# A change to a kernel

A Trainium2 kernel in raw Bass. Each change is traced through the code before it is run; then its result is given, and at the end why.

## The inputs

From the reference program:

~~~python
D_MODEL = 1024
BATCH = 1
SEQ = 512
DEPTH = 1
GRID_W = 64
CTX_LEN = 256
D_FF = 2816
MACARON_WEIGHT = 0.5
S5_WIDTH = 512
S5_GROUP = 16
S5_GROUPS = S5_WIDTH // S5_GROUP
S5_STATE = 64
GLA_HEADS = 4
GLA_DK = 64
GLA_DV = 128
GLA_KEY = GLA_HEADS * GLA_DK
GLA_VAL = GLA_HEADS * GLA_DV
GLA_GATE_RANK = 16
GLA_GATE_NORM = 16.0
GLA_CHUNK = 64
N_DIR = 2
N_BRANCH = 2
N_MOD = 9
RMS_EPS = 1e-6
D_IN = S5_WIDTH + 2 * GLA_KEY + 2 * GLA_VAL + N_DIR * GLA_GATE_RANK + N_BRANCH * D_MODEL
kernel_name = 'hybrid_s5_gla_macaron_dit_layer'
f32 = jnp.float32
~~~

The reference program's inputs, by name, type and shape:

~~~text
x: float32 [1, 512, 1024]
c: float32 [1, 1024]
ctx: float32 [1, 256, 1024]
c_ctx: float32 [1024]
ada_w: float32 [1, 1024, 9216]
ada_b: float32 [1, 9216]
ffn1_norm: float32 [1, 1024]
ffn1_w_gate: float32 [1, 1024, 2816]
ffn1_w_up: float32 [1, 1024, 2816]
ffn1_w_down: float32 [1, 2816, 1024]
mix_norm: float32 [1, 1024]
w_in: float32 [1, 1024, 4128]
s5_lambda_re: float32 [1, 2, 32, 64]
s5_lambda_im: float32 [1, 2, 32, 64]
s5_log_dt: float32 [1, 2, 32]
s5_b_re: float32 [1, 2, 32, 64, 16]
s5_b_im: float32 [1, 2, 32, 64, 16]
s5_c_re: float32 [1, 2, 32, 16, 64]
s5_c_im: float32 [1, 2, 32, 16, 64]
s5_d: float32 [1, 512]
s5_glu_w: float32 [1, 512, 512]
s5_glu_b: float32 [1, 512]
s5_out: float32 [1, 512, 1024]
gla_gate_up: float32 [1, 2, 16, 256]
gla_gate_b: float32 [1, 2, 256]
gla_norm: float32 [1, 512]
gla_out: float32 [1, 512, 1024]
w_o: float32 [1, 1024, 1024]
ffn2_norm: float32 [1, 1024]
ffn2_w_gate: float32 [1, 1024, 2816]
ffn2_w_up: float32 [1, 1024, 2816]
ffn2_w_down: float32 [1, 2816, 1024]
final_norm: float32 [1024]
~~~

## The kernel

This version passes the check below. Parts that the changes do not touch are left out, as marked.

~~~python
from contextlib import ExitStack
import math
import numpy as np
import concourse.bass as bass
from concourse import mybir
F32 = mybir.dt.float32
F32R = mybir.dt.float32r
I32 = mybir.dt.int32
ALU = mybir.AluOpType
ACT = mybir.ActivationFunctionType
AX = mybir.AxisListType
P = 128
# ... lines 13 to 18 left out
G, GC, SP5 = 32, 16, 64
W5 = G * GC
NDIR = 2
DG = NDIR * G
CH = 8
NCH = NT // CH
LCH = NL // CH
# ... lines 26 to 68 left out
BATCHES = G // 8
# ... lines 70 to 85 left out
ADA_START = 2
ADA_RING0, ADA_RING = 6, 2
ADA_EARLY = 4
ADA_MIX = 7
ADA_BOTH = 5
def ada_vecs(g):
    return 2 if g < ADA_BOTH else 1
def ada_added(g, k):
    return sum(KD * ada_vecs(q) for q in range(ADA_START, g)) + k * ada_vecs(g)
FOLDS = 2
FOLD_BLOCKS = 2 * FOLDS
FOLD_ROWS = P // FOLD_BLOCKS
def fold_width(g):
    return D if ada_vecs(g) == 2 else D // 2
def folds_made(g):
# ... lines 101 to 106 stand in the diff
    return ADA_START if nth == 0 else None if nth == 1 else ADA_START + nth - 1
UNIT, JOB = {}, {}
def _number(table, parts):
    n = 0
    for name, count in parts:
        table[name] = n
        n += count
    table["end"] = n
_number(UNIT, [("ffn1", FFN_UNITS - 2), ("q0", 1), ("q1", 1), ("glr", 1), ("k", 2), ("v", 4), ("u", 4), ("r", 4),
               ("gb", 8), ("ga", 8), ("mb", 4), ("glu", 2), ("ma", 4), ("wo", 8), ("ffn2", FFN_UNITS)])
GLA_ORDER = [("ket", 0, 1), ("sc", 0, 1), ("u", 1, 1), ("kv", 0, 2), ("u", 2, 1), ("z", 2, 1),
             ("ket", 1, 1), ("sc", 1, 1), ("u", 3, 1), ("kv", 1, 2), ("z", 3, 1), ("u", 4, 1), ("r", 0, 1), ("out", 1, 4),
             ("ket", 2, 1), ("sc", 2, 1), ("u", 5, 1), ("kv", 2, 2), ("r", 1, 1),
             ("ket", 3, 1), ("sc", 3, 1), ("u", 6, 1), ("kv", 3, 2), ("u", 7, 1), ("r", 2, 1), ("out", 3, 4)]
GLA_JOBS = sum(count for _, _, count in GLA_ORDER)
# ... lines 122 to 199 left out
        return JOB["wo_b"] + n - UNIT["wo"] - 4
    v = n - (UNIT["q0"] - 4)
    if 0 <= v < 2:
        tail = PARTS1[-1]
        return Seg(JOB["ffn1"] + tail.jobs, tail.tiles, tail.side, tail.late).gu(2 + v)
    if 2 <= v < 4:
        return JOB["norm1"] - KD + 4 * (v - 2) + 3
    raise ValueError(n)
TWO_PI = 2 * math.pi
PI_1 = 6.28125
PI_2 = float(np.float32(np.round((TWO_PI - PI_1) * 2**20) / 2**20))
PI_3 = float(np.float32(TWO_PI - PI_1 - PI_2))
ROUND = 12582912.0
PI_MAX = 3.1415925
# ... lines 214 to 220 stand in the diff
    base = (nc.sbuf_base + 63) // 64 * 64
    top = [base]
    def place(name, shape, dt, at=None):
        size = int(np.prod(shape[1:])) * 4
        off = top[0] if at is None else at
        t = nc.alloc_sbuf_tensor_at(name, shape, dt, offset=off)
        if at is None:
            top[0] += (size + 63) // 64 * 64
        assert off + size <= nc.sbuf_usable_end, (name, off + size)
        return t
    KB = 1024
    w_raw = place("w_raw", [P, SLOTS, 1024], F32)
    w_hi_at = top[0]
    w_hi = place("w_hi", [P, SLOTS, 1024], F32R)
# ... lines 235 to 238 left out
    h_lo = place("h_lo", [P, KD, NT], F32R)
    x_at = top[0]
    x = place("x", [P, KD, NT], F32)
    ident = place("ident", [P, P], F32)
    ones = place("ones", [P, P], F32)
    vt = place("vt", [P, P], F32)
    mod = place("mod", [P, NADA, 2], F32)
    amul = place("amul", [P, 3, KD, 2], F32)
    cs = place("cs", [P, KD, 2], F32)
    fold_ones = place("fold_ones", [P, FOLD_BLOCKS], F32)
    eps = place("eps", [P, 1], F32)
    halfpi = place("halfpi", [P, 1], F32)
    sgn = place("sgn", [P, 1], F32)
    nsgn = place("nsgn", [P, 1], F32)
# ... lines 253 to 259 stand in the diff
    scratch_at = top[0]
    act_hi = place("act_hi", [P, SEG, NT], F32R)
    act_lo = place("act_lo", [P, SEG, NT], F32R)
    silu = place("silu", [P, 2, NT], F32)
    fold_at = top[0]
    gu = place("gu", [P, 2, NT], F32)
    fold_sb = place("fold_sb", [P, D], F32, at=fold_at)
    ssq = place("ssq", [P, NT], F32)
    rstd_w = place("rstd_w", [P, NT // P, P], F32)
    s5_at = top[0] - 2 * NT * 4
    ada_at = (nc.sbuf_usable_end - 4 * (ADA_RING + 2) * D) // 64 * 64
    ada_w = place("ada_w", [P, ADA_RING, D], F32, at=ada_at)
    ada_acc = place("ada_acc", [P, 2, D], F32, at=ada_at + 4 * ADA_RING * D)
    vecs = place("vecs", [P, P], F32, at=ada_at + 4 * ADA_RING * D)
    m = [scratch_at]
# ... lines 275 to 283 left out
    u_t = mix("u_t", [P, 4, CH, NCH])
    m[0] = u_at + 4 * G * CH * GC
    ut_at = m[0]
    ut = mix("ut", [P, G, NCH])
# ... lines 288 to 320 left out
    hb = place("hb", [P, LCH, G], F32, at=v_at)
    y_tok = place("y_tok", [LCH, CH, W5], F32, at=u_at)
# ... lines 323 to 339 left out
    squares = place("squares", [P, 6, D], F32, at=scratch_at)
    scaled = place("scaled", [P, KD, NT], F32, at=scratch_at)
    ada_row = place("ada_row", [2, 2, D], F32, at=ada_at + 4 * ADA_RING * D)
    assert scratch_at + 32 * KB <= s5_at
    def first_tile(g, k):
        if g:
            return (ada_hi, ada_lo)[k // ADA_EARLY][:, k % ADA_EARLY, :]
        return ada_w0[:, k, :] if k < ADA_RING0 else ada_last[:, k - ADA_RING0, :]
    s5p = [s5_at]
    def prep(name, shape):
        t = place(name, shape, F32, at=s5p[0])
        s5p[0] += (int(np.prod(shape[1:])) * 4 + 63) // 64 * 64
        assert s5p[0] <= ada_at, name
        return t
    bm = prep("bm", [P, NDIR, 8, GC])
# ... lines 355 to 361 stand in the diff
    coef = prep("coef", [P, 2, DG])
    bb = prep("bb", [P, NDIR, 8, GC])
    bbs = prep("bbs", [P, NDIR, 8, GC])
    cm = prep("cm", [P, NDIR, 8, GC])
    cms = prep("cms", [P, NDIR, 8, GC])
    s5t_at = s5p[0]
    bp = prep("bp", [P, 4, CH, GC])
    cp = prep("cp", [P, 2, 4, 9, GC])
    ptmp = prep("ptmp", [P, 4, 9, GC])
    bt_sb = prep("bt_sb", [P, 4, P])
    s5t = place("s5t", [P, 16, DG], F32, at=s5t_at)
    lam_in = place("lam_in", [DG, 2, P], F32, at=s5t_at + 4 * KB)
    out_sb = place("out_sb", [P, 4, D], F32, at=h_at)
    xg = place("xg", [P, KD, NL], F32, at=h_at + 16 * KB)
    st_at = s5_at + 2 * NT * 4
# ... lines 377 to 396 left out
    def lat(j):
        return ps[:, 2 * (j % 4), :]
# ... lines 399 to 455 left out
    with ExitStack() as es:
# ... lines 457 to 459 left out
        slot_read = [sem(f"slot_read{s}") for s in range(4)]
# ... lines 461 to 472 left out
        consts = sem("consts")
        small_in = sem("small_in")
# ... lines 475 to 520 left out
        bp_ok = sem("bp_ok")
        c_out = [sem("c_out0"), sem("c_out1")]
        b_out = sem("b_out")
        k_ok = sem("k_ok")
# ... lines 525 to 583 left out
            eng.wait_ge(job_done, j + 1)
        def product_done(eng, q, i):
            eng.wait_ge(product_ok, NPROD * q + i + 1)
        def block_consumed(eng, b):
            kind, n, i = BLOCKS[b]
            if kind == "group":
                product_done(eng, n, i)
            else:
                is_done(eng, down_job(n, 2 * i + 1))
        def block_free(eng, b):
            if b < 2 * SLOTS:
                is_done(eng, down_job(0, 0) - KD + 2 * (b // 2) + 1)
            else:
                block_consumed(eng, b - 2 * SLOTS)
        def raw_here(eng, n):
# ... lines 599 to 606 stand in the diff
            before = KD * g + k - ADA_RING
            return ada_added(before // KD, before % KD + 1)
        @block.sync
        def _(sp):
            def unit(n, src, view):
                s = n % 4 if isinstance(n, int) else None
                sp.wait_ge(w_split, n + 1)
                sp.dma_start(view, src).then_inc(w_here[s], 16)
            def raw(s, k, c):
                return w_raw[:, s, 0:k * c].rearrange("p (k c) -> p k c", k=k)
            def ada_tile(g, k, first=False):
                s = k % ADA_RING
                if not first:
                    sp.wait_ge(acc_ok, ada_slot_free(g, k))
                sp.dma_start(ada_w[:, s, :], ada_src(g, k)).then_inc(ada_here[s], 16)
# ... lines 622 to 632 left out
            def s5_batch(i):
                sp.wait_ge(s5_in_used, i + 1)
                gs = bass.ds(i * 8, 8)
                for d in range(NDIR):
                    for q, name in enumerate(("s5_b_re", "s5_b_im")):
                        src = a[name][0, d, gs].rearrange("g p c -> p g c")
                        sp.dma_start(bm[64 * q:64 * q + 64, d, :, :], src).then_inc(s5_in, 16)
                        sp.dma_start(bms[64 - 64 * q:128 - 64 * q, d, :, :], src).then_inc(s5_in, 16)
# ... lines 641 to 643 left out
            def ffn(first, pre, parts, with_ada):
# ... lines 645 to 647 left out
                def seg(part, i):
# ... lines 649 to 654 left out
                    for v in range(2 * tiles):
# ... lines 656 to 659 left out
                        sp.dma_start(raw(s, KD, P), gu_src[v % 2][:, :, bass.ds(i * (SEG * P) + (f0 + v // 2) * P, P)])\
# ... lines 661 to 667 left out
                    for v in range(part.downs):
# ... lines 669 to 674 left out
                        sp.dma_start(raw(s, tiles, c), wd_src[:, bass.ds(i * SEG + f0, tiles), c * v:c * v + c])\
                            .then_inc(w_here[s], 16)
                for part in parts:
                    for i in range(part.reps):
                        seg(part, i)
            ffn(UNIT["ffn1"], "ffn1", PARTS1, True)
            w_in = a["w_in"][0].rearrange("(k p) c -> p k c", p=P)
            def tall(n, count, c0, c=P):
                for q in range(count):
                    unit(n + q, w_in[:, :, c0 + q * P:c0 + q * P + c], raw((n + q) % 4, KD, c))
            def load_gate(t):
                g, s = (gate_a, gate_a_in) if t < KD else (gate_b, gate_b_in)
                sp.dma_start(g[:, t % KD, :], g_scr[:, t, :]).then_inc(s[t % KD], 16)
            def half_unit(n, src, q):
                unit(n, src[:, :, 256 * q:256 * q + 256], raw(n % 4, 4, 256))
            def y_matrices(b):
                if b >= 3:
# ... lines 692 to 698 stand in the diff
                sp.dma_start(stream2[b % 3][:, 2, :, :].rearrange("p g (t c) -> p g t c", c=GC),
                             c_scr[:, G + g0:G + g0 + 4, 0:8, :]).then_inc(st_here[b % 3], 16)
            tall(UNIT["q0"], 2, C_Q)
            tall(UNIT["glr"], 1, C_G, 2 * RANK)
            tall(UNIT["k"], 2, C_K)
            tall(UNIT["v"], 3, C_V)
            sp.wait_ge(xn_ok, 2 * KD)
            sp.dma_start(x_scr, x[:, :, 0:NL]).then_inc(x_spilled, 16)
            tall(UNIT["v"] + 3, 1, C_V + 3 * P)
            tall(UNIT["u"], 4, C_U)
            tall(UNIT["r"], 4, C_R)
            tall(UNIT["gb"], 2, C_GB)
            for q in range(4):
                for p in (2 * q, 2 * q + 1):
                    was_read(sp, GJ["u", p])
                for g in range(8):
                    dst = u_scr[:, :, 8 * q + g, :].rearrange("t c n -> c t n")
                    sp.dma_start(dst, u_t[GC * g:GC * g + GC, q, :, :]).then_inc(u_out, 16)
            sp.wait_ge(b_out, 16 + 16 * 4 * BATCHES)
            sp.wait_ge(s_ok, 4)
            for b in range(8):
                if b == 3:
                    sp.wait_ge(u_out, G * 16)
# ... lines 722 to 795 left out
        def _(pool):
            pool.sem_inc(w_split, 4)
            pool.memset(ident[:, :], 0.0).then_inc(pool_own, 1)
            pool.memset(ones[:, :], 1.0).then_inc(consts, 1)
            pool.memset(eps[:, :], EPS).then_inc(consts, 1)
            pool.memset(halfpi[:, :], math.pi / 2).then_inc(consts, 1)
            pool.wait_ge(pool_own, 1)
            pool.affine_select(out=ident[:, :], in_=ident[:, :], compare_op=ALU.not_equal, fill=1.0, base=0,
                               pattern=[[-1, P]], channel_multiplier=1).then_inc(consts, 1)
# ... lines 805 to 814 left out
            def split_low_rank(n):
# ... lines 816 to 818 left out
                src = w_raw[:, s, 0:c].rearrange("p (k c) -> p k c", k=KD)
                hi = w_hi[:, s, 0:c].rearrange("p (k c) -> p k c", k=KD)
                side = w_lo[:, s, 0:2 * c].rearrange("p (k h c) -> p h k c", k=KD, h=2)
                pool.tensor_scalar(hi, src, 1.0, 1.0, ALU.mult, ALU.mult).then_inc(hi_made, 1)
                pool.tensor_scalar(side[:, 1, :, :], src, 1.0, 1.0, ALU.mult, ALU.mult)
                pool.wait_ge(hi_made, n + 1)
                pool.tensor_tensor(side[:, 0, :, :], src, hi.bitcast(F32), ALU.subtract).then_inc(w_split, 1)
# ... lines 826 to 864 left out
            for b, (kind, n, i) in enumerate(BLOCKS):
# ... lines 866 to 868 left out
                if kind == "down":
                    src, hi, lo = raw_down(n, i), down_half(w_hi, b), down_half(w_lo, b)
                else:
                    src, hi, lo = block_source(n, i), half_of(w_hi, b), half_of(w_lo, b)
                pool.tensor_tensor(lo, src, hi.bitcast(F32), ALU.subtract).then_inc(block_lo, 1)
        @block.tensor
        def _(pe):
            def split_mm(terms):
                last = None
                first = True
                for n, term in enumerate(terms):
                    if len(term) == 2:
                        pe.wait_ge(*term)
                        continue
                    sh, sl, moving = term
                    for q, (st, part) in enumerate(((sl, 0), (sh, 1), (sh, 0))):
                        for mv in moving:
                            last = pe.matmul(mv[2], st, mv[part], start=(first and q == 0),
                                             stop=(n == len(terms) - 1 and q == 2))
                    first = False
                return last
            def wv(s, k, c):
                return [w[:, s, 0:k * c].rearrange("p (k c) -> p k c", k=k) for w in (w_hi, w_lo)]
            def transpose(o, i):
                return pe.transpose(o, i, ident[0:i.shape[0], 0:i.shape[0]])
            pe.wait_ge(consts, 8)
            pe.wait_ge(vec_in, 16 * 9)
            transpose(lat(JOB["vec"])[:, 0:P], vecs[:, :]).then_inc(job_done, 1)
            for k in range(KD):
                j = JOB["x"] + k
                wait_read(pe, j)
                for t in range(6):
                    if k == 0:
                        pe.wait_ge(x_here[t], 16)
                    last = transpose((lat, ctx_)[t // 3](j)[:, P * (t % 3):P * (t % 3) + P], x_in[:, t, P * k:P * k + P])
                last.then_inc(job_done, 1)
            def row_products(g):
                j = JOB[f"row{g}"]
                wait_read(pe, j)
                for k in range(KD):
                    pe.wait_ge(ada_here0[g][k], 16)
                    for q in range(2):
                        last = pe.matmul((lat, ctx_)[q](j)[0:2, :], cs[:, k, :], first_tile(g, k)[:, 512 * q:512 * q + 512],
                                         start=(k == 0), stop=(k == KD - 1))
# ... lines 913 to 924 left out
            pe.wait_ge(small_in, 16 * SMALL)
# ... lines 926 to 932 left out
            for t in range(6):
                o = lat(j)[:, P * t:P * t + P] if t < 4 else ctx_(j)[:, P * (t - 4):P * (t - 3)]
                last = pe.matmul(o, root[:, t:t + 1].to_broadcast([P, P]), ident[:, :], start=True, stop=True)
# ... lines 936 to 939 left out
            pe.wait_ge(row_ok, 2)
            turn_row(0, 2)
            def s5_side(i, v, j):
                h = v // 2
                pe.wait_ge(bp_ok, i * 8 + (v + 1))
                if v % 2 == 0:
                    if v == 0:
                        pe.wait_ge(s5_in, i * (16 * 14) + 16 * 14)
                        for d in range(NDIR):
                            for q in range(2):
                                c = (2 * d + q) * P
                                transpose(ctx_(j)[:, c:c + P],
                                          c_in[:, d, q:q + 2, :].rearrange("p r s -> p (r s)"))
                    for g in range(4):
                        last = transpose(lat(j)[:, P * g:P * g + P], bp[:, g, :, :].rearrange("p s c -> p (s c)"))
# ... lines 955 to 961 stand in the diff
            def ada_sums(cols, g):
                for t in range(KD):
                    for v in range(ada_vecs(g)):
                        last = pe.matmul(cols[:, t, v:v + 1], ada_vec(g, v)[:, P * t:P * t + P], ones[:, 0:1],
                                         start=True, stop=True)
                return last
            def folded_sums(cols, g):
                pe.wait_ge(folded, folds_made(g))
                n = FOLD_BLOCKS
                for t in range(fold_width(g) // FOLDS // P):
                    last = pe.matmul(cols[:, n * t:n * t + n], ada_vec(g, 0)[:, P * t:P * t + P], fold_ones[:, :],
                                     start=True, stop=True)
                return last
            def ada_job(g, j):
# ... lines 976 to 985 left out
            def norm_sum(j, n):
# ... lines 987 to 989 left out
                for t in range(n // P):
                    o = lat(j + 1)[:, P * t:P * t + P] if t < 4 else ctx_(j + 1)[:, P * (t - 4):P * (t - 3)]
                    last = pe.matmul(o, rstd_w[:, t, :], ident[:, :], start=True, stop=True)
# ... lines 993 to 999 left out
            def spread(o, tiles, made):
                pe.wait_ge(*made)
                for c, t in enumerate(tiles):
                    last = pe.matmul(o[:, P * c:P * c + P], root[:, t:t + 1].to_broadcast([P, P]), ident[:, :], start=True, stop=True)
# ... lines 1004 to 1010 left out
            def half_spread(h):
                pe.wait_ge(rstd_half_ok[h], 1)
                for t in range(2):
                    last = pe.matmul(rstd_half(h)[:, P * t:P * t + P], root[:, 2 * h + t:2 * h + t + 1].to_broadcast([P, P]), ident[:, :],
# ... lines 1015 to 1260 left out
            pe.wait_ge(small_in, 16 * (SMALL + 4))
# ... lines 1262 to 1344 left out
            def state_inputs(b, j):
# ... lines 1346 to 1350 left out
                for q in range(4):
                    g = (4 * b + q) % G
# ... lines 1353 to 1373 left out
            def outputs(b):
# ... lines 1375 to 1377 left out
                for q in range(4):
                    g = 4 * b + q
                    o = lat(j)[0:LCH, P * q:P * q + P]
                    c0 = NC // CH
# ... lines 1382 to 1386 left out
            def turn_y(p):
# ... lines 1388 to 1392 left out
                for c in (2 * p, 2 * p + 1):
                    for t in range(CH):
# ... lines 1395 to 1533 left out
        def _(act):
# ... lines 1535 to 1537 left out
                ins.then_inc(act_own, 1)
                act.wait_ge(act_own, own[0])
            rows = [("ada_b", 72), ("ffn1_norm", 8), ("mix_norm", 8), ("ffn2_norm", 8), ("final_norm", 8), ("c", 8),
                    ("c_ctx", 8), ("s5_glu_b", 4), ("gla_gate_b", 4)]
            r0 = 0
            for name, n in rows:
                src = a[name]
                while len(src.shape) > 1:
                    src = src.rearrange("a b -> (a b)") if len(src.shape) == 2 else src.rearrange("a b c -> (a b c)")
                act.dma_start(vecs[r0:r0 + n, :], src.rearrange("(r p) -> r p", p=P)).then_inc(vec_in, 16)
                r0 += n
            for q, name in enumerate(("s5_lambda_re", "s5_lambda_im")):
                for h in range(2):
                    act.dma_start(lam_in[:, q, SP5 * h:SP5 * h + SP5], a[name][0].rearrange("d g p -> (d g) p"))\
                        .then_inc(small_in, 16)
# ... lines 1553 to 1560 stand in the diff
            for t in range(3):
                row_squares(t)
            j = JOB["vec"]
            is_done(act, j)
            act.activation(vt[:, :], lat(j)[:, 0:P], ACT.Copy).then_inc(slot_read[j % 4], 1)
            was_read(act, j)
            for v, row in enumerate((104, 112)):
                ins = act.activation(cs[:, :, v], vt[:, row:row + 8], ACT.Silu)
            ins.then_inc(silu_c, 1)
            for t in range(3, 6):
                row_squares(t)
            act.wait_ge(ms_ok, 6)
            act.activation(root[:, :], root[:, :], ACT.Sqrt, bias=eps[:, :], scale=1.0 / D).then_inc(root_ok, 1)
            j = JOB["row1"]
            is_done(act, j)
# ... lines 1576 to 1597 left out
            def s5_out(i, f, j_value):
                g0 = bass.ds(i * 8 + (G * (f % 2) + 4 * (f // 2)), 4)
                act.wait_ge(*j_value)
                act.dma_start(b_scr[g0].rearrange("g p c -> p g c"), bt_sb[:, :, :]).then_inc(b_out, 16)
                act.wait_ge(bp_ok, i * 8 + (2 * f + 2))
                act.dma_start(c_scr[:, g0, :, :], cp[:, f % 2, :, :, :]).then_inc(c_out[f % 2], 16)
# ... lines 1604 to 1642 left out
            def ffn(jobs, parts, n, act_base, blocks_of_h=None, tile_hi=None):
                def seg(part, i):
                    js = Seg(jobs + part.jobs, part.tiles, part.side)
                    g = ADA_START + part.segs + i
                    for f in range(part.tiles):
                        jg, ju = js.gu(2 * f), js.gu(2 * f + 1)
                        dst, src = silu[:, f % 2, 0:n], lat(jg)
                        if n == NT:
                            dst, src = dst.rearrange("p (b c) -> p b c", b=2), both(jg, 384)
                        act.wait_ge(job_done, (jg + 1) + i * part.jseg)
                        act.activation(dst, src, ACT.Silu).then_inc(slot_read[jg % 4], 1)
# ... lines 1654 to 1660 left out
                            s5_out(i, f, (slot_read[j % 4], (j // 4 + 1) + i * (part.jseg // 4)))
                        dst, src = act_hi[:, f, 0:n], lat(ju)
                        if n == NT:
                            dst, src = dst.rearrange("p (b c) -> p b c", b=2), both(ju, 384)
                        if blocks_of_h and f == SEG - 1:
                            tile_hi(1)
                        if by_banks(part, f):
                            act.wait_ge(gu_half_ok, 1)
                            act.activation(*(t[:, 0, :] for t in (dst, src)), ACT.Copy).then_inc(act_half_ok, 1)
                            dst, src = (t[:, 1, :] for t in (dst, src))
                        act.wait_ge(gu_ok, i * SEG + (act_base + part.segs * SEG + f + 1))
                        act.activation(dst, src, ACT.Copy).then_inc(act_hi_ok, 1)
                        if blocks_of_h:
                            blocks_of_h(f)
                        if n == NT and part.segs == 0 and f == 0:
# ... lines 1676 to 1682 stand in the diff
                        fold_copies(g)
                        fold_copies_again(g)
                for part in parts:
                    for i in range(part.reps):
                        seg(part, i)
            act.wait_ge(xn_ok, KD)
            act.wait_ge(shift_ok, 1)
            for k in range(KD):
                for c, v in ((slice(0, NL), 0), (slice(NL, NT), 1)):
                    ins = act.activation(h_hi[:, k, c], scaled[:, k, c], ACT.Identity, bias=mod[:, k, v:v + 1])
                ins.then_inc(h_hi_ok, 1)
            act.activation(s5t[:, 1, :], s5t[:, 0, :], ACT.Exp).then_inc(s5_act, 1)
            ffn(JOB["ffn1"], PARTS1, NT, 0)
            act.activation(oms[:, 0:1], eps[:, :], ACT.Sqrt)
            for k in range(KD):
# ... lines 1698 to 1738 left out
            for d in range(2):
                for r in (RANK * d, RANK * (2 + d)):
                    act.dma_start(gate_up[r:r + RANK, d, :], a["gla_gate_up"][0, d]).then_inc(small_in, 16)
# ... lines 1742 to 1771 left out
            def take_u(p):
# ... lines 1773 to 1775 left out
                by_place = lat(j)[:, 0:CH * (c.stop - c.start)].rearrange("p (n t) -> p t n", t=CH)
# ... lines 1777 to 1837 left out
            nctx = NC // CH
            for name, b, j in CHUNK_JOBS:
# ... lines 1840 to 1849 left out
                else:
                    src = lat(j)[:, 0:4 * NCH].rearrange("p (g c) -> p c g", g=4)
                    dgs = slice(4 * b, 4 * b + 4)
                    lats, ctxs = src[:, 0:LCH, :], src[:, LCH:NCH, :]
# ... lines 1854 to 1864 left out
            for b in range(8):
                j = MJ["y", b]
                is_done(act, j)
                act.activation(y_tok[:, :, 64 * b:64 * b + 64].rearrange("p t (g c) -> p t g c", c=GC),
                               lat(j)[0:LCH, :].rearrange("p (g t c) -> p t g c", g=4, c=GC), ACT.Gelu_apprx_tanh)\
                    .then_inc(slot_read[j % 4], 1)
            def token_order(t):
                return t.rearrange("p (k t) -> p t k", t=CH)
            for c in range(4):
# ... lines 1874 to 1877 left out
                src = turned(c).rearrange("p (t k) -> p t k", t=CH)
                act.activation(token_order(y_hi[:, c, :]), src, ACT.Copy)
                act.activation(token_order(y32[:, c, :]), src, ACT.Copy).then_inc(yh_ok, 1)
# ... lines 1881 to 1970 left out
            def group(q):
# ... lines 1972 to 1977 left out
                def quarter(n):
                    t, h, src = quarters_of(q)[n]
                    c = slice(HT * h, HT * h + HT)
                    if q % 2 == 0:
# ... lines 1982 to 1987 left out
                        act.activation(silu[:, t, c], src, ACT.Silu).then_inc(silu_ok, 1)
                    else:
                        act.wait_ge(gated_ok, 4 * m + n + 1)
                        act.activation(act_hi[:, 2 * (m % 2) + t, c], src, ACT.Copy).then_inc(gated_hi, 1)
# ... lines 1992 to 2013 left out
            act.wait_ge(rows_ok, 1)
            for t in range(4):
                j = JOB["out"] + t
                is_done(act, j)
                act.activation(out_sb[:, t, 0:512], ctx_(j), ACT.Copy, scale=root[:, t:t + 1]).then_inc(out_low, 1)
        @block.vector
        def _(dve):
            own = [0]
            def link(ins):
                own[0] += 1
                ins.then_inc(dve_own, 1)
                dve.wait_ge(dve_own, own[0])
            TT, TS, STT = dve.tensor_tensor, dve.tensor_scalar, dve.scalar_tensor_tensor
            dve.memset(sgn[0:64, :], -1.0).then_inc(consts, 1)
# ... lines 2028 to 2036 stand in the diff
            for q in range(2):
                dve.sem_inc(c_out[q], 16)
            f = [s5t[:, q, :] for q in range(16)]
            dt, lr, li, th = f[1], f[2], f[3], f[6]
            def s5_lambda():
                j = JOB["lam"]
                is_done(dve, j)
                dve.tensor_copy(li, lat(j)[:, DG:2 * DG])
                dve.tensor_copy(gn[:, :], lat(j)[:, P:P + 4])
                TS(lr, lat(j)[:, 0:DG], -1e-4, None, ALU.min).then_inc(slot_read[j % 4], 1)
            def s5_angle():
                was_read(dve, JOB["lam"])
                dve.wait_ge(s5_act, 1)
                TT(f[4], lr, dt, ALU.mult)
# ... lines 2051 to 2053 left out
                link(STT(f[6], f[7], -PI_1, f[5], ALU.mult, ALU.add))
                link(STT(f[6], f[7], -PI_2, f[6], ALU.mult, ALU.add))
                link(STT(f[6], f[7], -PI_3, f[6], ALU.mult, ALU.add))
# ... lines 2057 to 2061 left out
            def s5_powers():
# ... lines 2063 to 2078 left out
                for n in (1, 2, 4):
                    re, im = pr[:, 1:n + 1, :], pis[:, 1:n + 1, :]
                    re_n, im_n = (w[:, n:n + 1, :].to_broadcast([P, n, DG]) for w in (pr, pis))
# ... lines 2082 to 2092 left out
            def s5_link(i, ins):
                s5_n[0] += 1
                ins.then_inc(s5_own, 1)
                dve.wait_ge(s5_own, i * S5_LINKS + s5_n[0])
            def s5_input(i):
                dve.wait_ge(s5_in, i * (16 * 14) + 16 * 14)
                def c(q):
                    return coef[:, q, :].rearrange("p (d g) -> p d g", d=NDIR)[:, :, bass.ds(i * 8, 8)]\
                        .unsqueeze(3).to_broadcast([P, NDIR, 8, GC])
                s_bb, s_bbs, s_bm, s_bms, tmp = (t[:, :, :, :] for t in (bb, bbs, bm, bms, bb_t))
                TT(s_bb, s_bm, c(0), ALU.mult)
                TT(s_bbs, s_bms, c(0), ALU.mult)
                s5_link(i, TT(tmp, s_bms, c(1), ALU.mult))
                s5_link(i, TT(s_bb, s_bb, tmp, ALU.add))
                s5_link(i, TT(tmp, s_bm, c(1), ALU.mult))
                s5_link(i, TT(s_bbs, s_bbs, tmp, ALU.subtract))
            def half_power(q, n, rev):
# ... lines 2110 to 2112 left out
                return w.rearrange("p s g -> p g s").unsqueeze(3).to_broadcast([P, 4, n, GC])
            def half_matrix(t, h, n):
                return t[:, h % 2, 4 * (h // 2):4 * (h // 2) + 4, :].unsqueeze(2).to_broadcast([P, 4, n, GC])
            def s5_b(i, h):
                if h:
                    dve.wait_ge(bp_ok, i * 8 + 2 * h)
                tmp, rev = ptmp[:, :, 0:CH, :], h % 2 == 1
                s5_link(i, dve.tensor_copy(pw[:, :, :, :],
                                           powers[:, :, :, bass.ds(i * 8 + (G * (h % 2) + 4 * (h // 2)), 4)]))
                TT(bp[:, :, :, :], half_power(0, CH, rev), half_matrix(bb, h, CH), ALU.mult)
                s5_link(i, TT(tmp, half_power(1, CH, rev), half_matrix(bbs, h, CH), ALU.mult))
                TT(bp[:, :, :, :], bp[:, :, :, :], tmp, ALU.add).then_inc(bp_ok, 1)
            def s5_c(i, h):
                dve.wait_ge(bp_ok, i * 8 + (2 * h + 1))
                dve.wait_ge(c_out[h % 2], i * 32 + (16 * (h // 2) + 16))
                if h == 2:
                    dve.wait_ge(k_ok, i * 2 + 1)
                o, rev = cp[:, h % 2, :, :, :], h % 2 == 1
                TT(o, half_power(0, 9, rev), half_matrix(cm, h, 9), ALU.mult)
# ... lines 2132 to 2150 stand in the diff
                dve.wait_ge(ada_here[s], (g - ADA_START) * (16 * KD // ADA_RING) + 16 * (k // ADA_RING + 1))
                for v in range(ada_vecs(g)):
                    acc = ada_vec(g, v)
                    if k == 0:
                        TS(acc, tile, cs[:, k, v:v + 1], None, ALU.mult).then_inc(acc_ok, 1)
                    else:
                        dve.wait_ge(acc_ok, ada_added(g, k - 1) + v + 1)
                        STT(acc, tile, cs[:, k, v:v + 1], acc, ALU.mult, ALU.add).then_inc(acc_ok, 1)
            def ada_bias(cols, g):
                t, n = slice(KD * g, KD * g + KD), ada_vecs(g)
                return TT(mod[:, t, 0:n], cols[:, :, 0:n], vt[:, t].unsqueeze(2).to_broadcast([P, KD, n]), ALU.add)
            def fold(g):
                dve.wait_ge(fold_copied, folds_made(g) - 1)
                t, w = ada_vec(g, 0), fold_width(g)
                other = ada_vec(g, 1) if ada_vecs(g) == 2 else t[:, w:D]
# ... lines 2166 to 2184 left out
            def scale_cols(q, g_row):
                n = ada_vecs(3 * q + 1)
                STT(amul[:, q, :, 0:n], mod[:, 24 * q + 8:24 * q + 16, 0:n], 1.0,
                    vt[:, g_row:g_row + 8].unsqueeze(2).to_broadcast([P, 8, n]), ALU.add, ALU.mult).then_inc(cols_ok, 1)
# ... lines 2189 to 2196 left out
            def norm_root(j, n):
                was_read(dve, j)
                link(dve.reciprocal(root[:, 0:n // P], root[:, 0:n // P]))
                dve.tensor_copy(rstd_w[:, 0:n // P, :], root[:, 0:n // P].unsqueeze(2).to_broadcast([P, n // P, P]))\
# ... lines 2201 to 2203 left out
            def norm(q, n):
# ... lines 2205 to 2207 left out
                def xn(k):
                    if k >= 2:
                        dve.wait_ge(h_ok, KD * q + k - 1)
                    for c, v in parts:
                        ins = STT(gu[:, k % 2, c], x[:, k, c], amul[:, q, k, v:v + 1], rstd(j, c), ALU.mult, ALU.mult)
# ... lines 2213 to 2218 left out
                for k in range(KD):
# ... lines 2220 to 2223 left out
                    for c, v in parts:
                        ins = STT(h_lo[:, k, c], gu[:, k % 2, c], mod[:, 24 * q + k, v:v + 1],
# ... lines 2226 to 2295 left out
            def st_group(q):
# ... lines 2297 to 2299 left out
                def gated(n):
# ... lines 2301 to 2306 left out
                    STT(val, val, 0.5, silu[:, t, HT * h:HT * h + HT], ALU.mult, ALU.mult).then_inc(gated_ok, 1)
# ... lines 2308 to 2343 left out
            def st_down(m):
                for e in range(KD):
                    j = down_job(m, e)
                    is_done(dve, j)
                    STT(x[:, e, 0:NL], ps[:, DOWN_BANKS[m][e], :], mod[:, 64 + e, 0:1], x[:, e, 0:NL], ALU.mult, ALU.add)\
# ... lines 2349 to 2358 left out
            def ffn(jobs, parts, n, q, act_base):
                def seg(part, i):
# ... lines 2361 to 2366 left out
                    def read(j):
                        dve.wait_ge(slot_read[j % 4], (j // 4 + 1) + i * (part.jseg // 4))
# ... lines 2369 to 2371 left out
                    for f_ in range(tiles):
# ... lines 2373 to 2376 left out
                        if part.side:
                            if f_ == 0:
                                read(js.side(0))
                                dve.sem_inc(s5_in_used, 1)
                            s5_c(i, f_)
                        read(jg)
# ... lines 2383 to 2394 left out
                        if by_banks(part, f_):
                            up_a, sl_a = up[:, 0, :], sl[:, 0, :]
                            STT(up_a, up_a, 0.5, sl_a, ALU.mult, ALU.mult).then_inc(gu_half_ok, 1)
                            up_b, sl_b = up[:, 1, :], sl[:, 1, :]
                            STT(up_b, up_b, 0.5, sl_b, ALU.mult, ALU.mult).then_inc(gu_ok, 1)
# ... lines 2400 to 2403 left out
                        else:
                            STT(up, up, 0.5, sl, ALU.mult, ALU.mult).then_inc(gu_ok, 1)
# ... lines 2406 to 2422 left out
                        if part.side:
# ... lines 2424 to 2427 left out
                            s5_lags(i, f_, j, lambda: read(j))
# ... lines 2429 to 2431 left out
                    for k in range(KD):
# ... lines 2433 to 2437 left out
                        ins = STT(x[:, k, 0:NL], lat(j), mod[:, g, 0:1], x[:, k, 0:NL], ALU.mult, ALU.add)
                        if n == NT:
                            ins = STT(x[:, k, NL:NT], ctx_(j)[:, 0:NC], mod[:, g, 1:2], x[:, k, NL:NT],
# ... lines 2441 to 2457 left out
                    read(js.down(KD - 1))
                    assert not part.side or s5_n[0] == S5_LINKS
# ... lines 2460 to 2462 left out
            def late_down(js):
                def token(k, c, v, j):
                    is_done(dve, j)
                    STT(x[:, k, c], lat(j)[:, 0:c.stop - c.start], mod[:, 16 + k, v:v + 1], x[:, k, c], ALU.mult, ALU.add)\
# ... lines 2467 to 2497 left out
            def mixer_scaled(k):
                if k >= 2:
                    dve.wait_ge(h_ok, KD + k - 1)
                STT(gu[:, k % 2, 0:NL], x[:, k, 0:NL], amul[:, 1, k, 0:1], rstd_lat(), ALU.mult, ALU.mult).then_inc(xn_ok, 1)
            def mixer_low(k):
                dve.wait_ge(xn_ok, KD + k + 1)
                dve.wait_ge(h_hi_ok, KD + k + 1)
                STT(h_lo[:, k, 0:NL], gu[:, k % 2, 0:NL], mod[:, 24 + k, 0:1], h_hi[:, k, 0:NL].bitcast(F32),
                    ALU.add, ALU.subtract).then_inc(h_ok, 1)
            def norm_mixer():
# ... lines 2508 to 2517 left out
                def xn_ctx(k):
                    if k >= 2:
                        dve.wait_ge(hc_ok, k - 1)
                    STT(gu[:, k % 2, c], x[:, k, c], amul[:, 1, k, 1:2], rstd_ctx(), ALU.mult, ALU.mult).then_inc(xnc_ok, 1)
                xn_ctx(0)
                for k in range(KD):
# ... lines 2524 to 2527 left out
                    STT(h_lo[:, k, c], gu[:, k % 2, c], mod[:, 24 + k, 1:2], h_hi[:, k, c].bitcast(F32),
                        ALU.add, ALU.subtract).then_inc(hc_ok, 1)
            def scaled_tile(k, j):
                for c, v in ((slice(0, NL), 0), (slice(NL, NT), 1)):
                    rs = lat(j) if v == 0 else ctx_(j)[:, 0:NC]
                    ins = STT(scaled[:, k, c], x[:, k, c], amul[:, 0, k, v:v + 1], rs, ALU.mult, ALU.mult)
# ... lines 2534 to 2564 left out
            for k in range(KD):
                dve.wait_ge(h_hi_ok, k + 1)
                for c, v in ((slice(0, NL), 0), (slice(NL, NT), 1)):
                    ins = STT(h_lo[:, k, c], scaled[:, k, c], mod[:, k, v:v + 1], h_hi[:, k, c].bitcast(F32),
# ... lines 2569 to 2575 left out
            def cumulate(p):
# ... lines 2577 to 2588 left out
                TT(g_b[:, 0:NL].rearrange("p (c t) -> p c t", t=LC), gv[:, 0:8, :],
                   gv[:, 0:8, ref:ref + 1].to_broadcast([P, 8, LC]), ALU.subtract)
                TT(g_d[:, :].rearrange("p (c t) -> p c t", t=LC), gv[:, :, last:last + 1].to_broadcast([P, 12, LC]),
# ... lines 2592 to 2599 left out
            def masked(p):
                d, j = p % 2, GJ["sc", p]
                is_done(dve, j)
                for hp in range(2):
                    ins = dve.copy_predicated(at_sb[:, d, hp, :, :],
                                              tri[:, d, :].unsqueeze(1).to_broadcast([P, 4, P]).bitcast(I32),
                                              (lat, ctx_)[hp](j).rearrange("p (t c) -> p t c", t=4))
                ins.then_inc(slot_read[j % 4], 1)
            def states(p):
# ... lines 2609 to 2612 left out
                for half in range(2):
                    j = GJ["kv", p] + half
                    is_done(dve, j)
                    for q in range(3):
                        t = order[3 * half + q]
                        for par in ((0, 1) if d == 0 else (1, 0)):
# ... lines 2619 to 2629 left out
                            elif nxt is not None:
                                link(STT(nxt, prev, decay[:, p % 2, c:c + 1], kv, ALU.mult, ALU.add))
# ... lines 2632 to 2660 left out
            dve.tensor_reduce(oms[:, :], osq[:, :, :].rearrange("p t (h e) -> p (t h) e", h=HEADS), AX.X, ALU.add)\
                .then_inc(o_rs, 1)
            link(dve.tensor_copy(lam_s[:, :, 0, :], lam8[:, :, :]))
            for n in (1, 2, 4):
                re, im = (lam_s[:, c, 0:n, :] for c in range(2))
                re_n, im_n = (lam_s[:, c, n - 1:n, :].to_broadcast([P, n, DG]) for c in range(2))
# ... lines 2667 to 2676 left out
            TT(ov, ov, oms[:, :].unsqueeze(2).to_broadcast([P, 16, DV]), ALU.mult).then_inc(ybtok_ok, 1)
            was_read(dve, CJ["r", 3])
            for c in range(4):
                j = CJ["ybt", c]
                is_done(dve, j)
                STT(r_sb[:, c, :].rearrange("p (r w) -> p r w", w=GRID_W), lat(j).rearrange("p (w r) -> p r w", r=ROWS),
# ... lines 2683 to 2708 left out
            def power(k, n):
                return lambda c: lam_p(c)[:, k - 1:k, :].to_broadcast([P, n, DG])
            c0 = NC // CH
# ... lines 2712 to 2721 left out
            for h in range(LCH // SUP):
# ... lines 2723 to 2725 left out
                carried = xs[:, l0 - 1:l0, :].unsqueeze(2).to_broadcast([P, *shape])
                advance(cur, carried, lambda c: lam_p(c)[:, 0:SUP - 1, :].unsqueeze(1).to_broadcast([P, *shape]), shape)
            dve.wait_ge(scan_step, steps[0])
            dve.tensor_copy(hb[:, :, :], xs[:, NC // CH - 1:NC // CH - 1 + LCH, G:DG][:, ::-1, :]).then_inc(states_ok, 1)
# ... lines 2730 to 2741 left out
            for c in range(4):
                dve.wait_ge(yh_ok, c + 1)
                TT(y_lo[:, c, :].rearrange("p (k t) -> p t k", t=CH), turned(c).rearrange("p (t k) -> p t k", t=CH),
                   y_hi[:, c, :].bitcast(F32).rearrange("p (k t) -> p t k", t=CH), ALU.subtract).then_inc(yl_ok, 1)
# ... lines 2746 to 2780 left out
            def wo_add(k):
                j, c = JOB["wo"] + k, slice(0, NL) if k < 4 else HALF[0]
                is_done(dve, j)
                STT(x[:, k, c], lat(j)[:, 0:c.stop], mod[:, 40 + k, 0:1], x[:, k, c], ALU.mult, ALU.add)\
                    .then_inc(slot_read[j % 4], 1)
            def wo_add_b(k):
                j, c = JOB["wo_b"] + k, HALF[1]
                is_done(dve, j)
                STT(x[:, 4 + k, c], lat(j)[:, 0:NL // 2], mod[:, 44 + k, 0:1], x[:, 4 + k, c], ALU.mult, ALU.add)\
# ... lines 2790 to 2810 left out
            def xn_half(h, k):
# ... lines 2812 to 2816 left out
                STT(xn_tile(k), x[:, k, c], amul[:, 2, k, 0:1], rstd_half(h), ALU.mult, ALU.mult).then_inc(made, 1)
            def low_half(h, k):
# ... lines 2819 to 2821 left out
                STT(h_lo[:, k, c], xn_tile(k), mod[:, 48 + k, 0:1], h_hi[:, k, c].bitcast(F32),
# ... lines 2823 to 2869 left out
_INS = ['x', 'c', 'ctx', 'c_ctx', 'ada_w', 'ada_b', 'ffn1_norm', 'ffn1_w_gate', 'ffn1_w_up', 'ffn1_w_down', 'mix_norm',
        'w_in', 's5_lambda_re', 's5_lambda_im', 's5_log_dt', 's5_b_re', 's5_b_im', 's5_c_re', 's5_c_im', 's5_d',
        's5_glu_w', 's5_glu_b', 's5_out', 'gla_gate_up', 'gla_gate_b', 'gla_norm', 'gla_out', 'w_o', 'ffn2_norm',
        'ffn2_w_gate', 'ffn2_w_up', 'ffn2_w_down', 'final_norm']
def kernel(**inputs):
# ... lines 2875 to 2880 left out
    for name in _INS:
        v = _np.ascontiguousarray(inputs[name])
        arrays[f"in_{name}_dram"] = v
        args[name] = nc.dram_tensor(f"in_{name}_dram", v.shape, _mybir.dt.from_np(v.dtype), kind="ExternalInput").ap()
    out = nc.dram_tensor("out_0_dram", (1, NL, D), _mybir.dt.float32, kind="ExternalOutput").ap()
# ... lines 2886 to 2888 left out
~~~

## The check

Each version is built for the chip and then run in the instruction-level simulator with its race detector on. The run must end, and the outputs must be finite and agree with the reference within bounds. A version can fail by a data race, a semaphore race, a deadlock, NaN or inf, wrong values, a read of memory that it has not written, or a refusal by the build. The simulator fills memory that was never written with NaN and refuses most reads of bytes that still belong to an earlier tile.

## Change 1, to the kernel above

~~~diff
--- before.py
+++ after.py
@@ -101,6 +101,7 @@
     return FOLDS * (g - ADA_START)
 def is_folded(g):
     return ADA_START < g < ADA_MIX
+STRIP = 32
 def ada_acc0(g):
     return 1 if g > ADA_MIX else 0
 def ada_summed(nth):
@@ -214,7 +215,7 @@
 def build(nc, a, out):
     b_scr = nc.dram_tensor("b_scr", [DG, P, P], F32).ap()
     c_scr = nc.dram_tensor("c_scr", [P, DG, 9, GC], F32).ap()
-    k_scr = nc.dram_tensor("k_scr", [GC, G, 15, GC], F32).ap()
+    k_scr = nc.dram_tensor("k_scr", [G // 4, P, 15, GC], F32).ap()
     x_scr = nc.dram_tensor("x_scr", [P, KD, NL], F32).ap()
     u_scr = nc.dram_tensor("u_scr", [CH, GC, G, NCH], F32).ap()
     g_scr = nc.dram_tensor("g_scr", [P, 2 * KD, NL], F32).ap()
@@ -253,7 +254,8 @@
     lam8 = place("lam8", [P, 2, DG], F32)
     gn_in = place("gn_in", [4, P], F32)
     gn = place("gn", [P, 4], F32)
-    dg5 = place("dg5", [GC, G], F32)
+    dg5 = place("dg5", [P, G // 4], F32)
+    strip_eye = place("strip_eye", [P, GC], F32)
     root = place("root", [P, NT // P], F32)
     decay = place("decay", [P, 2, 12], F32)
     oms = place("oms", [P, 16], F32)
@@ -355,7 +357,7 @@
     bms = prep("bms", [P, NDIR, 8, GC])
     c_in = prep("c_in", [P, NDIR, 3, SP5])
     bb_t = prep("bb_t", [P, NDIR, 8, GC])
-    kf = prep("kf", [GC, 4, 15, GC])
+    kf = prep("kf", [P, 15, GC])
     powers = prep("powers", [P, 2, 9, DG])
     pr, pis = powers[:, 0, :, :], powers[:, 1, :, :]
     pw = prep("pw", [P, 2, 9, 4])
@@ -599,8 +601,8 @@
             eng.wait_ge(w_here[n % 4], 16 * (n // 4 + 1))
         def pool_low_made(eng, b):
             eng.wait_ge(block_lo, POOL_LOWS[b])
-        S5_LINKS = 4 + 12 + 2
-        SMALL = 7
+        S5_LINKS = 4 + 12
+        SMALL = 10
         def ada_src(g, k):
             return a["ada_w"][0][P * k:P * k + P, g * D:g * D + D]
         def ada_slot_free(g, k):
@@ -692,7 +694,7 @@
                     is_done(sp, MJ["y", b - 3])
                 g0 = 4 * b
                 for g in range(4):
-                    lags = bass.AP(k_scr.tensor, (g0 + g) * 15 * GC, [[GC, CH], [G * 15 * GC, GC], [1, P]])
+                    lags = bass.AP(k_scr.tensor, (b * P + STRIP * g) * 15 * GC, [[GC, CH], [15 * GC, GC], [1, P]])
                     sp.dma_start(stream2[b % 3][:, 0, g, :], lags).then_inc(st_here[b % 3], 16)
                 sp.dma_start(stream2[b % 3][:, 1, :, :].rearrange("p g (t c) -> p g t c", c=GC),
                              c_scr[:, g0:g0 + 4, 1:9, :]).then_inc(st_here[b % 3], 16)
@@ -955,7 +957,7 @@
                 else:
                     lag0 = h % 2
                     for g in range(4):
-                        last = pe.matmul(lat(j)[0:GC, P * g:P * g + P], bb[:, h % 2, 4 * (h // 2) + g, :],
+                        last = pe.matmul(lat(j)[STRIP * g:STRIP * g + GC, 0:P], bb[:, h % 2, 4 * (h // 2) + g, :],
                                          cp[:, h % 2, g, lag0:lag0 + 8, :].rearrange("p s c -> p (s c)"),
                                          start=True, stop=True)
                 last.then_inc(job_done, 1)
@@ -1553,8 +1555,10 @@
             act.dma_start(s5t[:, 0, :], a["s5_log_dt"][0].rearrange("d g -> (d g)").partition_broadcast(P))\
                 .then_inc(small_in, 16)
             act.dma_start(gn_in[:, :], a["gla_norm"][0].rearrange("(r p) -> r p", p=P)).then_inc(small_in, 16)
-            act.dma_start(dg5[:, :], a["s5_d"][0].rearrange("(g c) -> c g", c=GC),
-                          allow_slow_non_contiguous=True).then_inc(small_in, 16)
+            act.wait_ge(consts, 9)
+            for g in range(4):
+                act.dma_start(dg5[STRIP * g:STRIP * g + GC, :], a["s5_d"][0].rearrange("(b g c) -> g c b", g=4, c=GC)[g],
+                              allow_slow_non_contiguous=True).then_inc(small_in, 16)
             def row_squares(t):
                 act.wait_ge(x_here[t], 16)
                 act.activation(squares[:, t, :], x_in[:, t, :], ACT.Square, accum_out=root[:, t:t + 1]).then_inc(ms_ok, 1)
@@ -1676,7 +1680,7 @@
                             s5_trig()
                         if part.side and f % 2:
                             act.wait_ge(k_ok, i * 2 + (f // 2 + 1))
-                            act.dma_start(k_scr[:, bass.ds(i * 8 + 4 * (f // 2), 4), :, :], kf[:, :, :, :])\
+                            act.dma_start(k_scr[bass.ds(i * 2 + f // 2, 1)].rearrange("b p l c -> (b p) l c"), kf[:, :, :])\
                                 .then_inc(k_out, 16)
                     if n == NT and ADA_START < g < ADA_MIX:
                         ada_tile(g, KD - 1)
@@ -2028,9 +2032,12 @@
             dve.memset(sgn[64:128, :], 1.0).then_inc(consts, 1)
             dve.memset(nsgn[0:64, :], 1.0).then_inc(consts, 1)
             dve.memset(nsgn[64:128, :], -1.0).then_inc(consts, 1)
+            dve.memset(dg5[:, :], 0.0).then_inc(consts, 1)
             link(dve.memset(fold_ones[:, :], 0.0))
             for b in range(FOLD_BLOCKS):
                 dve.memset(fold_ones[FOLD_ROWS * b:FOLD_ROWS * b + FOLD_ROWS, b:b + 1], 1.0)
+            dve.wait_ge(consts, 9)
+            dve.tensor_reduce(strip_eye[:, :], ident[:, :].rearrange("p (g c) -> p c g", g=4)[:, 0:GC, :], AX.X, ALU.add)
             dve.sem_inc(s5_in_used, 1)
             dve.sem_inc(b_out, 16)
             dve.sem_inc(k_out, 16)
@@ -2132,19 +2139,17 @@
                 s5_link(i, TT(ptmp[:, :, :, :], half_power(1, 9, rev), half_matrix(cms, h, 9), ALU.mult))
                 TT(o, o, ptmp[:, :, :, :], ALU.subtract).then_inc(bp_ok, 1)
             def s5_lags(i, h, j, read):
-                src = lat(j)[0:GC, :].rearrange("p (g t c) -> p g t c", g=4, c=GC)
+                src = lat(j)[:, 0:P].rearrange("p (t c) -> p t c", c=GC)
                 if h % 2 == 0:
                     dve.wait_ge(k_out, i * 32 + (16 * (h // 2) + 16))
-                    dve.tensor_copy(kf[:, :, 7:15, :], src).then_inc(slot_read[j % 4], 1)
+                    dve.tensor_copy(kf[:, 7:15, :], src).then_inc(slot_read[j % 4], 1)
                     read()
                     return
-                dve.tensor_copy(kf[:, :, 0:7, :], src[:, :, 0:7, :])
-                TT(kf[:, :, 7, :], src[:, :, 7, :], kf[:, :, 7, :], ALU.add).then_inc(slot_read[j % 4], 1)
-                dve.wait_ge(bp_ok, i * 8 + min(2 * h + 3, 8))
-                tmp = ptmp[0:GC, :, 0, :]
-                s5_link(i, TT(tmp, dg5[:, bass.ds(i * 8 + 4 * (h // 2), 4)].unsqueeze(2).to_broadcast([GC, 4, GC]),
-                              ident[0:GC, 0:GC].unsqueeze(1).to_broadcast([GC, 4, GC]), ALU.mult))
-                TT(kf[:, :, 7, :], kf[:, :, 7, :], tmp, ALU.add).then_inc(k_ok, 1)
+                dve.tensor_copy(kf[:, 0:7, :], src[:, 0:7, :])
+                TT(kf[:, 7, :], src[:, 7, :], kf[:, 7, :], ALU.add).then_inc(slot_read[j % 4], 1)
+                read()
+                b = i * 2 + h // 2
+                STT(kf[:, 7, :], strip_eye[:, :], dg5[:, b:b + 1], kf[:, 7, :], ALU.mult, ALU.add).then_inc(k_ok, 1)
             def ada_add(g, k):
                 s = k % ADA_RING
                 tile = ada_w[:, s, :]
~~~

### Trace

1. The hunks in order.
- `STRIP = 32` is added.
- `k_scr` becomes [8, 128, 15, 16] in DRAM.
- `dg5` becomes [128, 8], and `strip_eye` [128, 16] is new.
- `kf` becomes [128, 15, 16].
- `S5_LINKS` goes from 18 to 16, and `SMALL` from 7 to 10.
- The `lags` access pattern in `y_matrices` gets a new offset and partition stride.
- The lag matmuls write `lat(j)[32g:32g+16, 0:128]` instead of `lat(j)[0:16, 128g:...]`.
- ScalarE waits `consts` at 9 and issues four `dg5` DMAs.
- The store of `kf` to `k_scr` is reshaped.
- VectorE gains `memset(dg5)` with an increment of `consts`, a wait for `consts` at 9 and a `tensor_reduce` into `strip_eye`.
- `s5_lags` is rewritten.

2. `k_scr` addresses. One block holds 128*15*16 = 30720 elements and one partition row holds 240. The store for trip i, half f//2 goes to block 2i + f//2: block 0 for i=0, f=1, and block 7 for i=3, f=3. The load for b, g starts at (128b + 32g)*240. It takes 16 rows of stride 240, with 8 windows stepped by 16 and 128 long. The largest offset within a row is 7*16+127 = 239, inside the row. For b=7, g=3, the last row is 7*128+96+15 = 1007, below 1024. Layout and reader agree.

3. Lag matmuls. `bb[:, h%2, 4*(h//2)+g, :]` is [128, 16], so each output has 16 partitions, starting at 0, 32, 64 or 96. Could one `start=True` damage another strip? The Trainium skill's PSUM page gives the cleared region as the bank times the quadrants written, and each g has its own quadrant. Each group is also a single matmul. No damage.

4. VectorE now reads `lat(j)[:, 0:P]`, including partitions 16..31 of each quadrant, which these matmuls leave alone. Was that PSUM ever written? The eight `JOB["x"]` jobs transpose full [128, 128] blocks into `lat(j)[:, 0:128]`. They are consecutive, so all four slots get every partition written. The stale values are finite and land only in `kf` rows that step 2's loads never touch (rows 32g..32g+15 are read). This closes.

5. `SMALL`: two lambda names times two halves is 4, then `s5_log_dt`, `gla_norm` and four `dg5` DMAs make 10. The later wait uses `SMALL + 4` and follows the same constant. Source: 512 elements as (b=8, g=4, c=16), index [g], giving [16, 8]. That matches group 4b+g in column b. The count holds.

6. `S5_LINKS`: the removed link ran at h=1 and h=3, two per trip, so 18 becomes 16. The removed `bp_ok` wait protected `ptmp`, which `s5_lags` no longer writes. In its place `read()` waits on the slot_read increment carried by the `TT` on `kf[:, 7, :]`, so the following `STT` reads a finished value. Column b = 2i + h//2 runs 0..7. The `STT` uses fp32 SBUF operands with a [P,1] scalar, which is legal.

7. `strip_eye`: viewing `ident` as (g=4, c=32), keeping c<16 and summing over g gives 1 where p%32 == c, else 0. It is read only in `s5_lags`, long afterwards on the same queue, with many linked instructions between. The `dg5` rows the DMAs skip are zeroed by the memset, and ScalarE's wait at 9 puts that memset before the DMAs. Values are right.

8. Space: `kf` falls from 3840 to 960 bytes a partition. `dg5` plus `strip_eye` stay within a pair of 64-byte places, against 128 bytes before. No pressure.

9. Count of `consts`. Pool increments it at `memset(ones)`, `memset(eps)`, `memset(halfpi)` and `affine_select(ident)`: 4. VectorE increments it at the two `sgn` and two `nsgn` memsets: 4. That totals 8, matching the old `pe.wait_ge(consts, 8)`. The new `memset(dg5)` makes VectorE's share 5 and the total 9. The two new waits ask for 9, which needs all of them. Neither blocks an increment: VectorE's five are issued before its wait, and Pool's four do not depend on ScalarE. No deadlock.

10. Does the TensorE wait still cover `ident`? The diff leaves `pe.wait_ge(consts, 8)` as it was. Eight can now be reached by VectorE's five plus Pool's first three (`ones`, `eps`, `halfpi`), with `affine_select` outstanding. It can equally be reached by Pool's four plus four of VectorE's. Pool's select also sits behind `pool.wait_ge(pool_own, 1)`. So different sets of increments meet this wait.

11. Does a later wait restore the order? Next is `pe.wait_ge(vec_in, 16 * 9)`, fed by ScalarE DMAs that precede ScalarE's new wait at 9, so it carries nothing from Pool. Then `transpose(lat(JOB["vec"])[:, 0:P], vecs[:, :])` reads `ident`. The printed lines put nothing between that read and `affine_select`'s in-place write. In practice the DMAs probably take longer than the select, so values may well be right, but the order is not established by any semaphore. The fault remains on every schedule as an ambiguous wait; the unordered `ident` access is its consequence.

12. Weighing: layout, counts, links and PSUM strips close. The one fault found is the stale threshold of 8 on a semaphore that now receives nine increments from two engines. It is met at TensorE's first instruction. The forecast is a semaphore race, with a data race on `ident` as the alternative report.

Verdict before the run: it fails with a semaphore race (chance of passing: 8 in 100).

### Result

The version failed with a semaphore race.

~~~text
SemaphoreRace: PE (I-1743) waits for semaphore $134 consts >= 8, which can be met by DVE (I-12600) (incremented it to 1), Pool (I-826) (incremented it to 2), DVE (I-12601) (incremented it to 3), Pool (I-827) (incremented it to 4), DVE (I-12602) (incremented it to 5), Pool (I-828) (incremented it to 6), DVE (I-12603) (incremented it to 7), DVE (I-12604) (incremented it to 8) and also by DVE (I-12600) (incremented it to 1), Pool (I-826) (incremented it to 2), DVE (I-12601) (incremented it to 3), Pool (I-827) (incremented it to 4), DVE (I-12602) (incremented it to 5), Pool (I-828) (incremented it to 6), DVE (I-12603) (incremented it to 7), Pool (I-830) (incremented it to 9): on hardware the wait may pass after either.
~~~

## Trying a fix

Step 10 found this fault: PE I-1743 is `pe.wait_ge(consts, 8)`, and the two lists are its mixed sets, one ending with DVE I-12604 and one with Pool I-830. The added `memset(dg5)` is the ninth increment. The repair makes this wait count all nine.

~~~diff
--- before.py
+++ after.py
@@ -894,5 +894,5 @@
             def transpose(o, i):
                 return pe.transpose(o, i, ident[0:i.shape[0], 0:i.shape[0]])
-            pe.wait_ge(consts, 8)
+            pe.wait_ge(consts, 9)
             pe.wait_ge(vec_in, 16 * 9)
             transpose(lat(JOB["vec"])[:, 0:P], vecs[:, :]).then_inc(job_done, 1)
~~~

At nine, the only set that meets the wait is four Pool and five VectorE increments, so `affine_select` is ordered before the first transpose. ScalarE and VectorE already wait for nine, and no increment needs TensorE, so no deadlock follows. The remaining risk is a second fault that this one hid, in the strip matmuls, the full-partition PSUM read or the reshaped `k_scr` store, or a stale `consts` threshold in left-out lines. The printed counts and addresses agree, so a pass is expected. Chance of passing: 86 in 100.

The patched version passed the check.

The pass confirms the one-line patch: with `pe.wait_ge(consts, 9)` the check no longer finds two sets for the wait, and no second fault shows; the patched version was not run on a chip. It cures the fault, since `affine_select` now comes before the first transpose by semaphore. TensorE also waits for `memset(dg5)`, which its first transpose does not need; no part of the change is given up.

## Why change 1 failed

The deciding rule comes from the message: a wait must not be one that different sets of increments can meet. Before the change `consts` received eight increments, four from Pool and four from VectorE, so `pe.wait_ge(consts, 8)` needed all of them, the `affine_select` on `ident` included.

On a chip the missing order is real: the Trainium skill's architecture page says engines run in parallel and synchronize only through semaphores. If the select were late, the transposes would use a wrong `ident`. The `vec_in` DMAs probably hide this in time; harm on a chip is not run.

The trace in hindsight. The forecast was right, by the true cause: step 9 counted nine increments and step 10 set them against the unchanged wait for 8.

Step 12's "met at TensorE's first instruction" stands: the wait is the first instruction printed in that block. Steps 2, 3, 5 and 6 recount correctly, including 30720, 1007, 10 and 16.

Step 10's own example, VectorE's five plus Pool's first three, is the first set in the message. The pass of the patched version settles for the checker the doubts on the strips, `kf` and `strip_eye`. Step 4 rests partly on the left-out layout of `ctx_` and of the intervening jobs, and step 7 on left-out lines between `strip_eye` and its use.

To carry over. When a change adds an increment to a semaphore, recount the total and compare it with every existing wait on that semaphore, including waits on engines the change does not touch. A wait for less than the total is still safe if each increment that it does not count is ordered after the wait, or after the increments that it counts. Here `memset(dg5)` and the `affine_select` were ordered after neither.
